# A change to a kernel

A Trainium2 kernel in raw Bass. Each change is traced through the code before it is run; then its result is given, and at the end why.

## The inputs

From the reference program:

~~~python
D_MODEL = 1024
BATCH = 1
SEQ = 256
DEPTH = 1
CHUNK = 64
CONV_K = 4
GDN_HEADS = D_MODEL // 128
GDN_DK = 128
GDN_DV = 128
GDN_QK = GDN_HEADS * GDN_DK
GDN_V = GDN_HEADS * GDN_DV
GDN_CONV_CH = 2 * GDN_QK + GDN_V
SSD_P = 64
SSD_HEADS = D_MODEL // SSD_P
SSD_G = 2
SSD_N = 128
SSD_INNER = SSD_HEADS * SSD_P
SSD_BC = SSD_G * SSD_N
SSD_CONV_CH = SSD_INNER + 2 * SSD_BC
MIX_WIDTH = GDN_V + SSD_INNER
IN_WIDTH = GDN_CONV_CH + GDN_V + 2 * GDN_HEADS + SSD_INNER + SSD_CONV_CH + SSD_HEADS
N_EXPERTS = 32
TOP_K = 4
D_FF = D_MODEL
SWIGLU_ALPHA = 1.702
SWIGLU_LIMIT = 7.0
EXPERT_BLOCK = 128
EPS = 1e-6
_first_inputs = first_inputs
_narrow_inputs = first_inputs
NSA_HEADS = 8
NSA_KV_GROUPS = 2
NSA_HEADS_PER_GROUP = NSA_HEADS // NSA_KV_GROUPS
NSA_HEAD_DIM = 64
CMP_BLOCK = 32
CMP_STRIDE = 16
CMP_RATIO = CMP_BLOCK // CMP_STRIDE
CMP_HIDDEN = 256
SLC_BLOCK = 64
SLC_TOPK = 16
WINDOW = 512
Q_BLOCK = 128
GLA_HEADS = 4
GLA_KEY_DIM = 64
GLA_VAL_DIM = 128
GLA_RANK = 16
def setup_inputs(seed=0):
    out = dict(first_inputs(seed))
    for name, value in second_inputs(seed + 1).items():
        if name != "x":
            out[name + "_2"] = value
    return out
def setup_inputs(seed=0):
    import zlib
    import numpy as np
    out = dict(_drawn_inputs(seed))
    spreads = {}
    factors = {'ssd_d': 8.0,
     'g_mix_2': 8.0,
     'cmp_pos_k_2': 38.218,
     'cmp_w1_k_2': 4.803,
     'cmp_b1_k_2': 64.0,
     'cmp_w2_k_2': 4.559,
     'cmp_b2_k_2': 64.0,
     'cmp_pos_v_2': 33.275,
     'cmp_b1_v_2': 33.64,
     'cmp_b2_v_2': 33.611,
     'gla_b_a_2': 8.0,
     'gla_norm_g_2': 8.0,
     'g_ffn_2': 5.455,
     'b_grp_2': 64.0,
     'b_exp_2': 24.296,
     'g_final_2': 8.287}
    for name, (base, spread) in spreads.items():
        noise = np.random.default_rng([zlib.crc32(name.encode()), seed]).standard_normal(out[name].shape)
        drawn = base * np.exp(spread * noise) if base else spread * noise
        out[name] = jnp.asarray(drawn.astype(out[name].dtype))
    for name, factor in factors.items():
        out[name] = (out[name] * factor).astype(out[name].dtype)
    return out
~~~

## The kernel

This version passes the check below. Parts that the changes do not touch are left out, as marked.

~~~python
import concourse.bass as bass
from concourse import mybir
from contextlib import ExitStack
import math
F32 = mybir.dt.float32
I32 = mybir.dt.int32
ALU = mybir.AluOpType
ACT = mybir.ActivationFunctionType
X_AXIS = mybir.AxisListType.X
P = 128
D = 1024
T = 2
KD = D // P
EPS = 1e-6
BIG = 1e30
SLOTS = 6
SLOT = 4096
NE = 32
CAP = 64
class Chain:
    def __init__(self, eng, sem):
        self.eng, self.sem, self.n = eng, sem, 0
# ... lines 23 to 29 left out
def program(nc, a, out):
    V, A, G, M = nc.vector, nc.scalar, nc.gpsimd, nc.tensor
# ... lines 32 to 35 left out
    def sem(name):
        if cleared:
            return cleared.pop(0)
        made.append(ctx.enter_context(nc.semaphore(name)))
        return made[-1]
# ... lines 41 to 56 left out
    ident = sb("ident", [P, P])
# ... lines 58 to 67 left out
    ps = ctx.enter_context(nc.psum_tensor("ps", [P, 8, 512], F32))
    def ar(at, *dims):
        n = math.prod(dims)
        assert at + n <= 25600, (at, dims)
        v = arena[:, at:at + n]
        if len(dims) == 1:
            return v
        names = "abcd"[:len(dims)]
        pat = f"p ({' '.join(names)}) -> p {' '.join(names)}"
        return v.rearrange(pat, **dict(zip(names, dims)))
# ... lines 78 to 81 left out
    x_res = ar(0, T, D)
    mix = ar(2048, T, 2 * D)
    c_v, c_a, c_g = Chain(V, sem("vector_order")), Chain(A, sem("scalar_order")), Chain(G, sem("gpsimd_order"))
    def vv(ins):
        return c_v(ins)
# ... lines 87 to 90 left out
    def bcast(ap, n):
        return ap.unsqueeze(len(ap.shape)).to_broadcast(list(ap.shape) + [n])
# ... lines 93 to 97 left out
    def cols(w, c0, n=512):
        return w[:, c0:c0 + n].rearrange("(k p) n -> p k n", p=P)
# ... lines 100 to 102 left out
    class Ring:
        def __init__(self, name):
            self.full = [sem(f"{name}_slot{s}_full") for s in range(SLOTS)]
            self.chunks, self.sent, self.used = [], 0, 0
# ... lines 107 to 178 left out
    with nc.Block() as block:
        @block.sync
        def _(sp):
# ... lines 182 to 187 left out
            at = 0
# ... lines 189 to 197 left out
        def _(pool):
# ... lines 199 to 205 left out
            gg(G.affine_select(out=ident[:, :], in_=ident[:, :], compare_op=ALU.not_equal, fill=1.0,
                               base=0, pattern=[[-1, P]], channel_multiplier=1))
            gg(G.affine_select(out=tri_le[:, :], in_=tri_le[:, :], compare_op=ALU.is_ge, fill=0.0,
                               base=0, pattern=[[1, P]], channel_multiplier=-1))
            G.affine_select(out=tri_lt[:, :], in_=tri_lt[:, :], compare_op=ALU.is_gt, fill=0.0,
                            base=0, pattern=[[1, P]], channel_multiplier=-1).then_inc(s_const, 1)
# ... lines 212 to 229 left out
        def _(act):
# ... lines 231 to 239 left out
            A.activation(rstd, ss, ACT.Sqrt, bias=eps_t, scale=1.0 / D).then_inc(s_ss, 1)
# ... lines 241 to 245 left out
            for t in range(T):
                act.wait_ge(s_hT, t + 1)
                for k2 in range(2):
                    A.activation(hT[:, 4 * k2:4 * k2 + 4, t * P:(t + 1) * P],
                                 ps[:, 4 + 2 * t + k2, :].rearrange("p (k m) -> p k m", k=4), ACT.Copy).then_inc(s_hTt, 1)
# ... lines 251 to 292 left out
    with nc.Block() as block:
# ... lines 294 to 341 left out
        def _(act):
# ... lines 343 to 353 left out
            A.activation(tmp24, tmp24, ACT.Ln, bias=1.0).then_inc(s_sp, 1)
# ... lines 355 to 367 left out
    x_tok = ar(6400, D)
# ... lines 369 to 394 left out
    with nc.Block() as block:
# ... lines 396 to 429 left out
        def _(act):
            def repeat_decays(t):
                A.activation(abc, bcast(dec[:, t, 8:24], P), ACT.Copy).then_inc(s_abc, 1)
            repeat_decays(0)
            for t in range(T):
# ... lines 435 to 445 left out
                A.activation(gss, gss, ACT.Sqrt, bias=eps_t, scale=1.0 / 512).then_inc(s_root3, 1)
        @block.vector
        def _(dve):
            for t in range(T):
# ... lines 450 to 465 left out
                V.tensor_tensor(xde.rearrange("p (h q) -> p h q", h=SH), xd, bcast(edec, SP_), ALU.mult).then_inc(s_m3, 1)
# ... lines 467 to 486 left out
                V.tensor_reduce(gss, ysq.rearrange("p (g n) -> p g n", g=2), X_AXIS, ALU.add).then_inc(s_var3, 1)
# ... lines 488 to 507 left out
    with nc.Block() as block:
# ... lines 509 to 548 left out
        def _(act):
# ... lines 550 to 558 left out
            for q in range(2):
                A.activation(rsT[:, 8 * q:8 * q + 8, :], rsT[:, 8 * q:8 * q + 8, :], ACT.Ln,
                             bias=(eps128_t, eps_t)[q]).then_inc(s_ln, 1)
            for q in range(2):
                act.wait_ge(s_ln, q + 1)
                A.activation(rsT[:, 8 * q:8 * q + 8, :], rsT[:, 8 * q:8 * q + 8, :], ACT.Exp, scale=-0.5).then_inc(s_len, 1)
# ... lines 565 to 609 left out
    with nc.Block() as block:
# ... lines 611 to 689 left out
        def _(act):
            def repeat_decays(t):
                A.activation(gbc, bcast(dec[:, t, 0:8], P), ACT.Copy).then_inc(s_gbc, 1)
            repeat_decays(0)
            for t in range(T):
# ... lines 695 to 698 left out
                A.activation(LM, LM, ACT.Exp, scale=-1.0).then_inc(s_ge, 1)
# ... lines 700 to 717 left out
                A.activation(oss, oss, ACT.Sqrt, bias=eps_t, scale=1.0 / P).then_inc(s_or, 1)
        @block.vector
        def _(dve):
            dve.wait_ge(s_gn, 16)
            for t in range(T):
# ... lines 723 to 744 left out
                V.tensor_tensor(Ug, banks(0, 2, GH, P), bcast(bt, P), ALU.mult).then_inc(s_gops, 1)
                dve.wait_ge(s_lm, 13 * t + 1)
                V.tensor_tensor(Xi, rep(ident[:, :], GH), LM, ALU.subtract).then_inc(s_xi, 1)
# ... lines 748 to 766 left out
                V.tensor_reduce(oss, osq, X_AXIS, ALU.add).then_inc(s_oss, 1)
# ... lines 768 to 778 left out
    rw = ar(14336, KD, NE)
    rb = ar(14592, NE)
    wo_t = ar(15616, 2 * 512)
    abias2 = ar(17408, 4, D)
    mods = ar(21504, 4, D)
    h2 = ar(2048, T, D)
    MAXP = T * P // CAP
    NI = MAXP * NE + 2
    slot_of = ar(13600, T, NI)
    gate_of = ar(13600 + T * NI, T, NI)
    iota_row = sb("iota_row", [P, 2, CAP])
# ... lines 790 to 811 left out
    ss2 = small[:, 224:226]
    s_p6 = sem("block6_parameters_loaded")
# ... lines 814 to 820 left out
    s_h2 = sem("second_normed_ready")
# ... lines 822 to 828 left out
    def dispatch_tables(dve, rank_bank):
        for t in range(T):
            vv(V.scalar_tensor_tensor(tmpe, ps[:, rank_bank, 32 * t:32 * t + 32], 1.0, sel[:, t, :], ALU.add, ALU.mult))
            for b in range(MAXP):
                vv(V.tensor_scalar(slot_of[:, t, b * NE:(b + 1) * NE], tmpe, -1.0 - b * CAP, None, ALU.add))
                if b:
                    vv(V.tensor_copy(gate_of[:, t, b * NE:(b + 1) * NE], gate_of[:, t, 0:NE]))
            vv(V.memset(slot_of[:, t, NI - 2:NI], -1.0))
            vv(V.memset(gate_of[:, t, NI - 2:NI], 0.0))
        vv(V.tensor_reduce(cmax[:, 0:1], ps[:, rank_bank, 64:96], X_AXIS, ALU.max))
        vv(V.tensor_scalar(cmax[:, 1:2], cmax[:, 0:1], float(CAP), 1.0, ALU.is_gt, ALU.add))
        for b in range(2, MAXP):
            vv(V.scalar_tensor_tensor(cmax[:, 1:2], cmax[:, 0:1], float(b * CAP), cmax[:, 1:2], ALU.is_gt, ALU.add))
        return V.tensor_copy(passes[0:1, 0:1], cmax[0:1, 1:2])
    def rank_matmuls(rank_bank):
        M.matmul(ps[:, rank_bank, 0:32], tri_lt[:, :], sel[:, 0, :])
        M.matmul(ps[:, rank_bank, 32:64], tri_lt[:, :], sel[:, 1, :], start=True, stop=False)
# ... lines 846 to 877 stand in the diff
                with sp.Fori(0, n - 1) as p:
                    load(0, p * items + items - 1)
                    with sp.Fori(0, items - 1) as q:
                        load(q + 1, p * items + items + q)
        def arrived(self, pe, s, i, k=KD, w=512):
# ... lines 883 to 914 stand in the diff
            G.memset(cb2, 0.0).then_inc(s_cz2, 1)
            gg(G.iota(iota_row[:, :, :], pattern=[[0, 2], [1, CAP]], base=0, channel_multiplier=0,
                      allow_small_or_imprecise_dtypes=True))
        @block.tensor
        def _(pe):
            pe.wait_ge(s_cb2, 1)
            for j in range(9):
                if j < 8:
                    if j >= 2:
                        pe.wait_ge(s_part, 4 + j - 1)
                    modulation_sums(pe, cb2, j % 2)
# ... lines 926 to 930 left out
                if j % 2 == 1 and j // 2 < 4:
                    i = j // 2
                    t, half = divmod(i, 2)
                    if i >= 2:
                        pe.wait_ge(s_mTt, i - 1)
                    for k in range(8):
                        last = M.transpose(ps[:, 4 + 2 * (i % 2) + k // 4, (k % 4) * P:(k % 4 + 1) * P],
                                           mix[:, t, (8 * half + k) * P:(8 * half + k + 1) * P], ident[:, :])
# ... lines 939 to 949 left out
            for t in range(T):
                pe.wait_ge(s_h2, t + 1)
                for k in range(KD):
                    last = M.transpose(ps[:, 4 + 2 * t + k // 4, (k % 4) * P:(k % 4 + 1) * P],
                                       h2[:, t, k * P:(k + 1) * P], ident[:, :])
# ... lines 955 to 964 left out
        def _(act):
            act.wait_ge(s_cz2, 1)
            A.activation(cb2[:, :, 0], convw[:, 156:164], ACT.Copy).then_inc(s_cb2, 1)
            for j in range(8):
# ... lines 969 to 976 left out
                t, half = divmod(i, 2)
                A.activation(mixT[:, 8 * half:8 * half + 8, t * P:(t + 1) * P],
                             banks(4 + 2 * (i % 2), 2, 8, P), ACT.Copy).then_inc(s_mTt, 1)
            for t in range(T):
                act.wait_ge(s_res, t + 1)
                A.activation(h2[:, t, :], x_res[:, t, :], ACT.Square, accum_out=ss2[:, t:t + 1]).then_inc(s_ss2, 1)
            act.wait_ge(s_ss2, 2)
            A.activation(ss2, ss2, ACT.Sqrt, bias=eps_t, scale=1.0 / D).then_inc(s_ss2, 1)
            for t in range(T):
                act.wait_ge(s_h2T, t + 1)
                for k2 in range(2):
                    A.activation(h2T[:, 4 * k2:4 * k2 + 4, t * P:(t + 1) * P],
                                 ps[:, 4 + 2 * t + k2, :].rearrange("p (k m) -> p k m", k=4), ACT.Copy).then_inc(s_h2Tt, 1)
            act.wait_ge(s_nm, 1)
            for t in range(T):
                A.activation(gate_of[:, t, 0:NE], lg[:, t, :], ACT.Exp, bias=nm[:, t:t + 1]).then_inc(s_el, 1)
        @block.vector
        def _(dve):
            dve.wait_ge(s_p6, 64)
            for j in range(8):
                dve.wait_ge(s_comb, 5 + j)
                i, half = divmod(j, 2)
                V.tensor_tensor(mods[:, i, 512 * half:512 * half + 512], ps[:, 2 + j % 2, :],
                                abias2[:, i, 512 * half:512 * half + 512], ALU.add).then_inc(s_modt, 1)
            dve.wait_ge(s_modt, 8)
            vv(V.scalar_tensor_tensor(mods[:, 2, :], mods[:, 2, :], 1.0, n2g, ALU.add, ALU.mult))
            dve.wait_ge(s_wout, 4)
            for t in range(T):
                vv(V.tensor_tensor(wo_t, banks(2 * t, 2, 1024), mods[:, 0, :], ALU.mult))
                V.tensor_tensor(x_res[:, t, :], x_res[:, t, :], wo_t, ALU.add).then_inc(s_res, 1)
                dve.wait_ge(s_res, t + 1)
# ... lines 1008 to 1015 stand in the diff
                select_top(dve, lg[:, t, :], 4, m8[:, t, :], sel[:, t, :], tmpe, s1)
            vv(V.tensor_tensor(selsum, sel[:, 0, :], sel[:, 1, :], ALU.add))
            V.tensor_scalar(nm, m8[:, :, 0], -1.0, None, ALU.mult).then_inc(s_nm, 1)
            dve.wait_ge(s_nm, 1)
            V.tensor_copy(gs, nm).then_inc(s_sel, 1)
            dve.wait_ge(s_el, 2)
            vv(V.tensor_tensor(gate_of[:, :, 0:NE], gate_of[:, :, 0:NE], sel, ALU.mult))
            vv(V.tensor_reduce(gs, gate_of[:, :, 0:NE], X_AXIS, ALU.add))
            vv(V.reciprocal(gs, gs))
            vv(V.tensor_tensor(gate_of[:, :, 0:NE], gate_of[:, :, 0:NE], bcast(gs, NE), ALU.mult))
            dve.wait_ge(s_rk, 1)
# ... lines 1027 to 1149 stand in the diff
        @block.tensor
        def _(pe):
            for t in range(T):
                last = M.transpose(ps[0:NE, 7, t * P:(t + 1) * P], gate_of[:, t, 0:NE], ident[:, :])
            last.then_inc(s_gT, 1)
        @block.scalar
        def _(act):
            act.wait_ge(s_gT, 1)
            A.activation(gT[0:NE, :], ps[0:NE, 7, 0:T * P], ACT.Copy).then_inc(s_gTt, 1)
    def start_acc(pe):
        pe.wait_ge(s_bdn, 16)
        pe.wait_ge(s_gTt, 1)
        for t in range(T):
            for d in range(2):
                M.matmul(ps[:, 2 * t + d, :], gT[0:NE, t * P:(t + 1) * P], bdn[0:NE, 512 * d:512 * d + 512],
                         start=True, stop=False, skip_group_check=True)
    experts(loads1, h2, start_acc)
# ... lines 1167 to 1217 left out
    with nc.Block() as block:
# ... lines 1219 to 1256 left out
        def _(act):
            for rnd in range(2):
                for t in range(T):
                    act.wait_ge(s_xr, 2 * rnd + t + 1)
                    A.activation(un[:, t, :], x_res[:, t, :], ACT.Square, accum_out=ss3[:, t:t + 1]).then_inc(s_fs, 1)
                act.wait_ge(s_fs, 2 * rnd + 2)
                A.activation(ss3, ss3, ACT.Sqrt, bias=eps_t, scale=1.0 / D).then_inc(s_fr, 1)
            for t in range(T):
                act.wait_ge(s_uT, t + 1)
                for k2 in range(2):
                    A.activation(uT[:, 4 * k2:4 * k2 + 4, t * P:(t + 1) * P],
                                 ps[:, 4 + 2 * t + k2, :].rearrange("p (k m) -> p k m", k=4), ACT.Copy).then_inc(s_uTt, 1)
# ... lines 1269 to 1276 left out
        def _(dve):
            g2m = mods[:, 3, :]
            for t in range(T):
                vv(V.tensor_tensor(acc_sb[:, t, :], banks(2 * t, 2, 1024), g2m, ALU.mult))
                V.tensor_tensor(x_res[:, t, :], x_res[:, t, :], acc_sb[:, t, :], ALU.add).then_inc(s_xr, 1)
            dve.wait_ge(s_p8, 32)
            for rnd in range(2):
                dve.wait_ge(s_fr, rnd + 1)
                vv(V.reciprocal(ss3, ss3))
                for t in range(T):
                    if rnd == 0:
                        V.scalar_tensor_tensor(x_res[:, t, :], x_res[:, t, :], ss3[:, t:t + 1], fg, ALU.mult, ALU.mult).then_inc(s_xr, 1)
                    else:
                        V.scalar_tensor_tensor(un[:, t, :], x_res[:, t, :], ss3[:, t:t + 1], mg, ALU.mult, ALU.mult).then_inc(s_un, 1)
# ... lines 1291 to 1310 left out
    S = ar(B + 3072, 2048)
# ... lines 1312 to 1364 left out
    with nc.Block() as block:
# ... lines 1366 to 1389 left out
        def _(pe):
            pe.wait_ge(s_p9, 128)
            M.transpose(ps[:, 6, 0:32], pos_rows[0:32, :], ident[0:32, 0:32]).then_inc(s_pT, 1)
# ... lines 1393 to 1429 left out
            M.transpose(ps[:, 5, 0:P], kdup, ident[:, :]).then_inc(s_kcT, 1)
# ... lines 1431 to 1433 left out
            for n, (t, br) in enumerate(UNITS):
# ... lines 1435 to 1437 left out
                for s in range(NH):
# ... lines 1439 to 1442 left out
                    at = score_at(s, Lk)
# ... lines 1444 to 1446 left out
                for part in range(parts_of(t, br)):
# ... lines 1448 to 1454 left out
                    else:
                        for i, s in enumerate(places):
                            for kt in range(t + 1):
                                at = (i * (t + 1) + kt) * P
# ... lines 1459 to 1465 left out
                    for i, s in enumerate(places):
# ... lines 1467 to 1470 left out
                        else:
                            c0 = C2.VS + 256 * (br - 1) + DH * g
                            for kt in range(t + 1):
                                at = (i * (t + 1) + kt) * P
# ... lines 1475 to 1478 left out
        def _(act):
# ... lines 1480 to 1484 left out
            A.activation(sg_nsa, z[:, :, C2.GATE:C2.GATE + 24], ACT.Sigmoid).then_inc(s_sg9, 1)
# ... lines 1486 to 1495 left out
            for n, (t, br) in enumerate(UNITS):
                Lk = DH if br == 0 else P * (t + 1)
                act.wait_ge(s_sm9, 2 * n + 2)
                A.activation(S[:, 0:NH * Lk], S[:, 0:NH * Lk], ACT.Exp, scale=DH ** -0.5).then_inc(s_ex, 1)
# ... lines 1500 to 1507 left out
        def _(dve):
# ... lines 1509 to 1553 left out
            for n, (t, br) in enumerate(UNITS):
# ... lines 1555 to 1577 left out
                V.tensor_tensor(sv, sv, bcast(rmax, Lk), ALU.subtract).then_inc(s_sm9, 1)
# ... lines 1579 to 1588 left out
                V.tensor_tensor(sv, sv, bcast(rsum, Lk), ALU.mult).then_inc(s_pr, 1)
# ... lines 1590 to 1598 left out
    LH, LK, LV, LR, SUB = 4, 64, 128, 16, 16
# ... lines 1600 to 1638 left out
    with nc.Block() as block:
# ... lines 1640 to 1690 left out
        def _(act):
# ... lines 1692 to 1698 left out
            A.activation(absx, absx, ACT.Ln, bias=1.0).then_inc(s_lae, 1)
            act.wait_ge(s_lb, 1)
            A.activation(bex, bex, ACT.Exp).then_inc(s_lbe, 1)
            for i in range(NSUB):
# ... lines 1703 to 1705 left out
                A.activation(kt[:, :, 0:L], kt[:, :, 0:L], ACT.Exp, scale=-1.0).then_inc(s_kee, 1)
            A.activation(silu_r, z[:, :, C2.GR:C2.GR + 512], ACT.Silu).then_inc(s_lr, 1)
            A.activation(z[:, :, C2.MA:C2.END], z[:, :, C2.MA:C2.END], ACT.Sigmoid).then_inc(s_lr, 1)
            for t in range(T):
                act.wait_ge(s_lsq, t + 1)
                A.activation(lss, lss, ACT.Sqrt, bias=eps_t, scale=1.0 / LV).then_inc(s_lrt, 1)
        @block.vector
        def _(dve):
# ... lines 1714 to 1738 left out
            for i in range(NSUB):
# ... lines 1740 to 1743 left out
                for hp in range(2):
                    at = 256 - SUB * (i + 1)
# ... lines 1746 to 1759 left out
            for t in range(T):
# ... lines 1761 to 1764 left out
                V.tensor_reduce(lss, osq2.rearrange("p (h v) -> p h v", h=LH), X_AXIS, ALU.add).then_inc(s_lsq, 1)
# ... lines 1766 to 1768 left out
                vv(V.tensor_tensor(oh, oh, bcast(lss, LV), ALU.mult))
# ... lines 1770 to 1796 left out
    s_n11 = sem("norm3_ready")
    s_nT = sem("norm3_transposed")
    s_nTt = sem("norm3_transposed_taken")
    s_l11 = sem("router2_logits_ready")
    s_g11 = sem("group_max_ready")
    s_e11 = sem("group_exponentials")
    s_m11 = sem("expert_max_ready")
    s_e12 = sem("expert_exponentials")
    s_s11 = sem("selection2_ready")
    s_k11 = sem("ranks2_ready")
    w_gt, w_up, w_d2 = a["w_gate_2"][0], a["w_up_2"][0], a["w_down_2"][0]
    def gate_up_down2(q):
# ... lines 1809 to 1815 stand in the diff
            sp.dma_start(rw2[:, :, 0:4], a["w_grp_2"][0].rearrange("(k p) e -> p k e", p=P)).then_inc(s_p11, 16)
            sp.dma_start(rw2[:, :, 4:36], a["w_exp_2"][0].rearrange("(k p) e -> p k e", p=P)).then_inc(s_p11, 16)
            sp.dma_start(rb2_[:, 0:4], row_everywhere(a["b_grp_2"][0])).then_inc(s_p11, 16)
            sp.dma_start(rb2_[:, 4:36], row_everywhere(a["b_exp_2"][0])).then_inc(s_p11, 16)
            sp.dma_start(fgn, row_everywhere(a["g_ffn_2"][0])).then_inc(s_p11, 16)
            loads2.load_first(sp, rb2)
        @block.tensor
        def _(pe):
            for i, o in enumerate((o_nsa, o_gla)):
                for t in range(T):
                    for k in range(4):
                        last = M.transpose(ps[:, 2 * i + k // 2, (k % 2) * 256 + t * P:(k % 2) * 256 + (t + 1) * P],
                                           o[:, t, k * P:(k + 1) * P], ident[:, :])
# ... lines 1829 to 1838 left out
            for t in range(T):
                pe.wait_ge(s_mxr, t + 1)
                for k in range(KD):
                    last = M.transpose(ps[:, 2 * t + k // 4, (k % 4) * P:(k % 4 + 1) * P], mx[:, t, k * P:(k + 1) * P], ident[:, :])
# ... lines 1843 to 1851 left out
            for t in range(T):
                pe.wait_ge(s_n11, t + 1)
                for k in range(KD):
                    last = M.transpose(ps[:, 2 * t + k // 4, (k % 4) * P:(k % 4 + 1) * P], h2b[:, t, k * P:(k + 1) * P], ident[:, :])
# ... lines 1856 to 1866 left out
        def _(act):
# ... lines 1868 to 1873 left out
            for t in range(T):
                act.wait_ge(s_r11, t + 1)
                A.activation(mx[:, t, :], x_res[:, t, :], ACT.Square, accum_out=ss3[:, t:t + 1]).then_inc(s_q11, 1)
            act.wait_ge(s_q11, 2)
            A.activation(ss3, ss3, ACT.Sqrt, bias=eps_t, scale=1.0 / D).then_inc(s_q11, 1)
# ... lines 1879 to 1882 left out
            for t in range(T):
                A.activation(gexp[:, t, :], lg2[:, t, 0:4], ACT.Exp, bias=gneg[:, t:t + 1]).then_inc(s_e11, 1)
            act.wait_ge(s_m11, 1)
            for t in range(T):
                A.activation(gate_of[:, t, 0:NE], lgm[:, t, :], ACT.Exp, bias=nm[:, t:t + 1]).then_inc(s_e12, 1)
        @block.vector
        def _(dve):
# ... lines 1890 to 1896 left out
            for t in range(T):
                V.tensor_tensor(x_res[:, t, :], x_res[:, t, :], banks(4 + 2 * t, 2, D), ALU.add).then_inc(s_r11, 1)
# ... lines 1899 to 1901 left out
            for t in range(T):
                V.scalar_tensor_tensor(h2b[:, t, :], x_res[:, t, :], ss3[:, t:t + 1], fgn, ALU.mult, ALU.mult).then_inc(s_n11, 1)
# ... lines 1904 to 1939 left out
    def expert_pairs(loads, x_tok, acc_start):
        KH = 4
        NP = NE // 2
        xgT, sg, y, yT = ar(7168, KD, P), ar(8192, 512), ar(8704, KH, P), ar(9216, KH, P)
        y2 = ar(9728, 2, 512)
        onehot, gated, GT = ar(12800, T, P), ar(13056, T, P), ar(13312, T, P)
        name, s_done = loads.name, loads.s_done
        s_one = sem(f"{name}_onehot_ready")
        s_gat = sem(f"{name}_gated_ready")
        s_xg = sem(f"{name}_gathered")
        s_xgt = sem(f"{name}_gathered_taken")
        s_sig = sem(f"{name}_silu_ready")
        s_y = sem(f"{name}_hidden_ready")
        s_yT = sem(f"{name}_hidden_transposed")
        s_yTt = sem(f"{name}_hidden_transposed_taken")
        s_GT = sem(f"{name}_gated_transposed")
        s_GTt = sem(f"{name}_gated_transposed_taken")
        s_y2 = sem(f"{name}_result_taken")
        with nc.Block() as block:
# ... lines 1959 to 1962 left out
            def _(pe):
                def gather(i):
                    pe.wait_ge(s_one, i + 1)
                    for k in range(KD):
                        for t in range(T):
                            last = M.matmul(ps[:, 6 + k // 4, (k % 4) * P:(k % 4 + 1) * P], x_tok[:, t, k * P:(k + 1) * P],
                                            onehot[:, t, :], start=(t == 0), stop=(t == T - 1))
                    last.then_inc(s_xg, 1)
# ... lines 1971 to 1973 left out
                with pe.Fori(0, n) as p:
                    with pe.Fori(0, NP) as q:
                        i = p * NP + q
                        pe.wait_ge(s_xgt, i + 1)
                        for which in range(2):
# ... lines 1979 to 1983 left out
                            last.then_inc(s_done, 1)
                        gather(i + 1)
                        pe.wait_ge(s_y, i + 1)
                        for k in range(KH):
                            last = M.transpose(ps[:, 5, k * P:(k + 1) * P], y[:, k, :], ident[:, :])
                        last.then_inc(s_yT, 1)
                        pe.wait_ge(s_gat, i + 1)
                        pe.wait_ge(s_xgt, i + 2)
                        for t in range(T):
                            last = M.transpose(ps[:, 6, t * P:(t + 1) * P], gated[:, t, :], ident[:, :])
                        last.then_inc(s_GT, 1)
                        w = [loads.arrived(pe, 4 + j, i, 4, 1024) for j in range(2)]
                        pe.wait_ge(s_yTt, i + 1)
# ... lines 1997 to 2001 left out
                        last.then_inc(s_done, 1)
                        pe.wait_ge(s_GTt, i + 1)
                        pe.wait_ge(s_y2, i * 2 + 2)
                        for t in range(T):
                            for d in range(2):
                                M.matmul(ps[:, 2 * t + d, :], GT[:, t, :], y2[:, d, :], start=False, stop=False,
                                         skip_group_check=True)
                M.matmul(ps[:, 7, 0:P], ident[:, :], ident[:, :]).then_inc(s_GT, 1)
            @block.scalar
            def _(act):
                def take_gathered(i):
                    act.wait_ge(s_xg, i + 1)
                    A.activation(xgT, banks(6, 2, KD, P), ACT.Copy).then_inc(s_xgt, 1)
                take_gathered(0)
                n = act.value_load(passes[0:1, 0:1], min_val=1, max_val=MAXP)
                with act.Fori(0, n) as p:
                    with act.Fori(0, NP) as q:
                        i = p * NP + q
                        act.wait_ge(s_done, i * 3 + 1)
                        A.activation(sg, ps[:, 4, :], ACT.Silu).then_inc(s_sig, 1)
                        act.wait_ge(s_done, i * 3 + 2)
                        take_gathered(i + 1)
                        act.wait_ge(s_yT, i + 1)
                        A.activation(yT, ps[:, 5, :].rearrange("p (k m) -> p k m", k=KH), ACT.Copy).then_inc(s_yTt, 1)
                        act.wait_ge(s_GT, i + 1)
                        A.activation(GT, ps[:, 6, 0:2 * P].rearrange("p (t m) -> p t m", t=T), ACT.Copy).then_inc(s_GTt, 1)
                        act.wait_ge(s_done, i * 3 + 3)
                        for d in range(2):
                            A.activation(y2[:, d, :], ps[:, (4, 7)[d], :], ACT.Copy).then_inc(s_y2, 1)
            @block.vector
            def _(dve):
                def make_onehot(i):
                    for t in range(T):
                        for j in range(2):
                            ins = V.tensor_scalar(onehot[:, t, halves[j]], iota_row[:, 0, :], slot_of[:, t, bass.ds(i * 2 + j, 1)],
                                                  None, ALU.is_equal)
                    ins.then_inc(s_one, 1)
                make_onehot(0)
                n = dve.value_load(passes[0:1, 0:1], min_val=1, max_val=MAXP)
                with dve.Fori(0, n) as p:
                    with dve.Fori(0, NP) as q:
                        i = p * NP + q
                        dve.wait_ge(s_done, i * 3 + 1)
# ... lines 2045 to 2049 left out
                        ins.then_inc(s_gat, 1)
                        dve.wait_ge(s_done, i * 3 + 2)
                        dve.wait_ge(s_sig, i + 1)
                        V.tensor_tensor(y.rearrange("p a b -> p (a b)"), ps[:, 5, :], sg, ALU.mult).then_inc(s_y, 1)
# ... lines 2054 to 2061 left out
    with nc.Block() as block:
# ... lines 2063 to 2069 left out
        def _(act):
            for t in range(T):
                act.wait_ge(s_r13, t + 1)
                A.activation(fin[:, t, :], x_res[:, t, :], ACT.Square, accum_out=ss3[:, t:t + 1]).then_inc(s_q13, 1)
            act.wait_ge(s_q13, 2)
            A.activation(ss3, ss3, ACT.Sqrt, bias=eps_t, scale=1.0 / D).then_inc(s_q13, 1)
        @block.vector
        def _(dve):
            for t in range(T):
                V.tensor_tensor(x_res[:, t, :], x_res[:, t, :], banks(2 * t, 2, D), ALU.add).then_inc(s_r13, 1)
# ... lines 2080 to 2082 left out
            for t in range(T):
                V.scalar_tensor_tensor(fin[:, t, :], x_res[:, t, :], ss3[:, t:t + 1], gfin, ALU.mult, ALU.mult).then_inc(s_f13, 1)
# ... lines 2085 to 2098 left out
~~~

## The check

Each version is built for the chip and then run in the instruction-level simulator with its race detector on. The run must end, and the outputs must be finite and agree with the reference within bounds. A version can fail by a data race, a semaphore race, a deadlock, NaN or inf, wrong values, a read of memory that it has not written, or a refusal by the build. The simulator fills memory that was never written with NaN and refuses most reads of bytes that still belong to an earlier tile.

## Change 1, to the kernel above

~~~diff
--- before.py
+++ after.py
@@ -846,32 +846,23 @@
         M.matmul(ps[:, rank_bank, 32:64], ones[:, :], sel[:, 0, :], start=False, stop=True)
         return M.matmul(ps[:, rank_bank, 64:96], ones[:, :], selsum)
     class ExpertLoads:
-        def __init__(self, name, chunks, bias=None):
-            self.name, self.chunks, self.bias = name, chunks, bias
+        def __init__(self, name, chunks, per_done):
+            self.name, self.chunks, self.per_done = name, chunks, per_done
+            self.steps = SLOTS // per_done
             self.full = [sem(f"{name}_slot{s}_full") for s in range(SLOTS)]
-            self.s_done = sem(f"{name}_gate_up_or_down_multiplied")
-            self.s_bias = sem(f"{name}_bias_loaded") if bias else None
-            self.bias_t = ar(5120, 2, 512)
-        def load_bias(self, sp, e):
-            for which in range(2):
-                for j in range(2):
-                    sp.dma_start(self.bias_t[halves[j], which, :],
-                                 self.bias(e, which, j).partition_broadcast(CAP)).then_inc(self.s_bias, 16)
+            self.s_done = sem(f"{name}_slots_multiplied")
         def load_first(self, sp, ring):
             for n in range(len(ring.chunks) - SLOTS, len(ring.chunks)):
                 sp.wait_ge(*ring.chunks[n][2])
                 s = n % SLOTS
                 src, k, w = self.chunks(0)[s]
                 sp.dma_start(slot(s, k, w), src).then_inc(self.full[s], 16)
-        def load_rest(self, sp, items, biases_used=None):
+        def load_rest(self, sp, items):
             n = sp.value_load(passes[0:1, 0:1], min_val=1, max_val=MAXP)
             def load(item, base):
                 for s, (src, k, w) in enumerate(self.chunks(item)):
-                    sp.wait_ge(self.s_done, base * 3 + s // 2 + 1)
+                    sp.wait_ge(self.s_done, base * self.steps + s // self.per_done + 1)
                     sp.dma_start(slot(s, k, w), src).then_inc(self.full[s], 16)
-                    if biases_used and s == 3:
-                        sp.wait_ge(biases_used, base * 2 + 2)
-                        self.load_bias(sp, item)
             with sp.Fori(0, items - 1) as q:
                 load(q + 1, q)
             with sp.If(n > 1):
@@ -883,32 +874,34 @@
             pe.wait_ge(self.full[s], i * 16 + 16)
             return slot(s, k, w)
     halves = [slice(CAP * j, CAP * (j + 1)) for j in range(2)]
+    def by_stripe(v):
+        return v.rearrange("p (k q) -> p q k", k=KD)
     def one(w, e):
         return w[e] if isinstance(e, int) else w[bass.ds(e, 1)].rearrange("o r c -> (o r) c")
     w_gu, w_dn, b_gu = a["moe_w_gu"][0], a["moe_w_down"][0], a["moe_b_gu"][0]
     def gate_up_down(e):
-        gu, dn = one(w_gu, e), one(w_dn, e)
-        return [(cols(gu, 512 * j), KD, 512) for j in range(4)] + [(cols(dn, 512 * j), KD, 512) for j in range(2)]
-    def gu_bias(e, which, j):
-        at = 1024 * which + 512 * j
-        if isinstance(e, int):
-            return b_gu[e, at:at + 512]
-        return b_gu[bass.ds(e, 1), at:at + 512].rearrange("o n -> (o n)")
-    loads1 = ExpertLoads("experts1", gate_up_down, gu_bias)
+        gu = one(w_gu, e).rearrange("(p k) n -> p k n", k=KD)
+        dn = one(w_dn, e)
+        return ([(gu[:, 2 * j:2 * j + 2, :], 2, 2048) for j in range(4)]
+                + [(dn[512 * j:512 * j + 512, :].rearrange("(k p) n -> p k n", p=P), 4, 1024) for j in range(2)])
+    loads1 = ExpertLoads("experts1", gate_up_down, 1)
     bdn = ar(17408, D)
+    bias_all = ar(5120, 512)
     s_bdn = sem("down_bias_loaded")
+    s_bgu = sem("gate_up_biases_loaded")
     with nc.Block() as block:
         @block.sync
         def _(sp):
             sp.dma_start(abias2.rearrange("p a b -> p (a b)"), row_everywhere(a["ada_b"][0][2 * D:6 * D])).then_inc(s_p6, 16)
             sp.dma_start(n2g, row_everywhere(a["norm2_g"][0])).then_inc(s_p6, 16)
-            sp.dma_start(rw, a["router_w"][0].rearrange("(k p) e -> p k e", p=P)).then_inc(s_p6, 16)
+            sp.dma_start(rw, a["router_w"][0].rearrange("(p k) e -> p k e", p=P)).then_inc(s_p6, 16)
             sp.dma_start(rb, row_everywhere(a["router_b"][0])).then_inc(s_p6, 16)
             ra.load(sp, len(ra.chunks))
             sp.wait_ge(s_modt, 8)
             sp.dma_start(bdn[0:NE, :], a["moe_b_down"][0]).then_inc(s_bdn, 16)
             sp.wait_ge(s_mT, 4)
-            loads1.load_bias(sp, 0)
+            for g in range(4):
+                sp.dma_start(bias_all[32 * g:32 * g + 32, :], b_gu[:, 512 * g:512 * g + 512]).then_inc(s_bgu, 16)
             loads1.load_first(sp, ra)
         @block.gpsimd
         def _(pool):
@@ -1008,8 +1001,10 @@
             dve.wait_ge(s_ss2, 3)
             vv(V.reciprocal(ss2, ss2))
             for t in range(T):
-                vv(V.scalar_tensor_tensor(h2[:, t, :], x_res[:, t, :], ss2[:, t:t + 1], mods[:, 2, :], ALU.mult, ALU.mult))
-                V.tensor_tensor(h2[:, t, :], h2[:, t, :], mods[:, 1, :], ALU.add).then_inc(s_h2, 1)
+                vv(V.scalar_tensor_tensor(wo_t, x_res[:, t, :], ss2[:, t:t + 1], mods[:, 2, :], ALU.mult, ALU.mult))
+                vv(V.tensor_tensor(by_stripe(h2[:, t, :]), wo_t.rearrange("p (q k) -> p q k", k=KD),
+                                   mods[:, 1, :].rearrange("p (q k) -> p q k", k=KD), ALU.add))
+                V.tensor_copy(ss2[:, t:t + 1], ss2[:, t:t + 1]).then_inc(s_h2, 1)
             dve.wait_ge(s_lg, 1)
             vv(V.tensor_tensor(lg, ps[:, 0, 0:64].rearrange("p (t e) -> p t e", t=T), rep(rb, T), ALU.add))
             for t in range(T):
@@ -1027,123 +1022,169 @@
             vv(dispatch_tables(dve, 1))
     def experts(loads, x_tok, acc_start):
         KH = 4
-        xgT, tg, tu, sg = ar(7168, KD, CAP), ar(8192, 512), ar(8704, 512), ar(9216, 512)
-        y, yT, y2 = ar(9728, KH, P), ar(10752, KH, P), ar(11776, 512)
-        onehot, gated, GT = ar(12800, T, CAP), ar(13056, T, P), ar(13312, T, P)
-        name, s_done, bias_t = loads.name, loads.s_done, loads.bias_t
+        NP = NE // 2
+        UN = 4
+        xgT = (ar(7168, KD, P), ar(8192, KD, P))
+        tg, tu, sg, y = ar(9216, 512), ar(9728, 512), ar(10240, 512), ar(10752, 512)
+        yT, y2 = ar(11264, KH, P), ar(11776, 512)
+        onehot, gated, GT = ar(12800, T, P), ar(13056, T, P), ar(13312, T, P)
+        bsel = ar(5632, 4, CAP)
+        pick, quarter = ar(4096, 36), ar(4136, 4)
+        name, s_done = loads.name, loads.s_done
         s_one = sem(f"{name}_onehot_ready")
         s_gat = sem(f"{name}_gated_ready")
+        s_bs = sem(f"{name}_bias_selector_ready")
         s_xg = sem(f"{name}_gathered")
         s_xgt = sem(f"{name}_gathered_taken")
-        s_bb = sem(f"{name}_biases_added")
         s_g = sem(f"{name}_gate_clamped")
         s_sig = sem(f"{name}_sigmoid_ready")
+        s_v = sem(f"{name}_up_steps")
         s_y = sem(f"{name}_hidden_ready")
         s_yT = sem(f"{name}_hidden_transposed")
         s_yTt = sem(f"{name}_hidden_transposed_taken")
         s_GT = sem(f"{name}_gated_transposed")
         s_GTt = sem(f"{name}_gated_transposed_taken")
         s_y2 = sem(f"{name}_result_taken")
-        s_v = sem(f"{name}_product_ready")
         with nc.Block() as block:
             @block.sync
             def _(sp):
-                loads.load_rest(sp, NE, s_bb)
+                loads.load_rest(sp, NE)
             @block.tensor
             def _(pe):
-                def gather(i):
-                    pe.wait_ge(s_one, i + 1)
-                    for k in range(KD):
+                def gather_half(half, bank):
+                    for k4 in range(4):
+                        k = 4 * half + k4
                         for t in range(T):
-                            last = M.matmul(ps[:, 6, k * CAP:(k + 1) * CAP], x_tok[:, t, k * P:(k + 1) * P], onehot[:, t, :],
-                                            start=(t == 0), stop=(t == T - 1))
+                            last = M.matmul(ps[:, bank, k4 * P:(k4 + 1) * P], x_tok[:, t, k * P:(k + 1) * P],
+                                            onehot[:, t, :], start=(t == 0), stop=(t == T - 1))
                     last.then_inc(s_xg, 1)
+                def scatter():
+                    for t in range(T):
+                        for j in range(2):
+                            last = M.matmul(ps[:, 2 * t + j, :], GT[halves[j], t, :], y2[halves[j], :], start=False, stop=False,
+                                            skip_group_check=True)
+                    return last
                 acc_start(pe)
-                gather(0)
+                pe.wait_ge(s_one, 1)
+                for half in range(2):
+                    gather_half(half, 6 + half)
+                pe.wait_ge(s_bgu, 64)
                 n = pe.value_load(passes[0:1, 0:1], min_val=1, max_val=MAXP)
                 with pe.Fori(0, n) as p:
-                    with pe.Fori(0, NE) as q:
-                        i = p * NE + q
-                        pe.wait_ge(s_xgt, i + 1)
-                        for which in range(2):
-                            w = [loads.arrived(pe, 2 * which + j, i) for j in range(2)]
-                            for k in range(KD):
+                    with pe.Fori(0, NE // UN) as q:
+                        for u in range(UN):
+                            i = p * NE + q * UN + u
+                            buf, ee = u // 2, u % 2
+                            pe.wait_ge(s_bs, i + 1)
+                            pe.wait_ge(s_GTt, i + 1)
+                            for which in range(2):
                                 for j in range(2):
-                                    last = M.matmul(ps[halves[j], 4 + which, :], xgT[:, k, :], w[j][:, k, :],
-                                                    start=(k == 0), stop=(k == KD - 1))
-                            last.then_inc(s_done, 1)
-                        gather(i + 1)
-                        pe.wait_ge(s_y, i + 1)
-                        for k in range(KH):
-                            last = M.transpose(ps[:, 7, k * P:(k + 1) * P], y[:, k, :], ident[:, :])
-                        last.then_inc(s_yT, 1)
-                        pe.wait_ge(s_gat, i + 1)
-                        pe.wait_ge(s_xgt, i + 2)
-                        for t in range(T):
-                            last = M.transpose(ps[:, 6, t * P:(t + 1) * P], gated[:, t, :], ident[:, :])
-                        last.then_inc(s_GT, 1)
-                        w = [loads.arrived(pe, 4 + j, i) for j in range(2)]
-                        pe.wait_ge(s_yTt, i + 1)
-                        for k in range(2 * KH):
-                            for j in range(2):
-                                last = M.matmul(ps[halves[j], 4, :], yT[:, k % KH, halves[k // KH]], w[j][:, k, :],
-                                                start=(k == 0), stop=(k == 2 * KH - 1))
-                        last.then_inc(s_done, 1)
-                        pe.wait_ge(s_GTt, i + 1)
-                        pe.wait_ge(s_y2, i + 1)
-                        for t in range(T):
-                            for j in range(2):
-                                M.matmul(ps[:, 2 * t + j, :], GT[halves[j], t, :], y2[halves[j], :], start=False, stop=False,
-                                         skip_group_check=True)
+                                    M.matmul(ps[halves[j], 4 + which, :], bsel[:, 2 * which + j, :], bias_all,
+                                             start=True, stop=False)
+                            if ee == 0:
+                                pe.wait_ge(s_xgt, i + 2)
+                            for s in range(4):
+                                w = loads.arrived(pe, s, i, 2, 2048)
+                                for k2 in range(2):
+                                    k = 2 * s + k2
+                                    for which in range(2):
+                                        for j in range(2):
+                                            at = 1024 * which + 512 * j
+                                            last = M.matmul(ps[halves[j], 4 + which, :], xgT[buf][:, k, CAP * ee:CAP * ee + CAP],
+                                                            w[:, k2, at:at + 512], start=False, stop=(k == KD - 1))
+                                last.then_inc(s_done, 1)
+                            if ee == 0:
+                                pe.wait_ge(s_one, p * NP + q * (UN // 2) + buf + 2)
+                            pe.wait_ge(s_y2, i + 1)
+                            gather_half(ee, 6)
+                            scatter()
+                            pe.wait_ge(s_y, i + 1)
+                            for k in range(KH):
+                                last = M.transpose(ps[:, 7, k * P:(k + 1) * P], y[:, k * P:(k + 1) * P], ident[:, :])
+                            last.then_inc(s_yT, 1)
+                            pe.wait_ge(s_gat, i + 1)
+                            for t in range(T):
+                                last = M.transpose(ps[:, 5, t * P:(t + 1) * P], gated[:, t, :], ident[:, :])
+                            last.then_inc(s_GT, 1)
+                            pe.wait_ge(s_xgt, i + 3)
+                            pe.wait_ge(s_yTt, i + 1)
+                            for k in range(2 * KH):
+                                if k % KH == 0:
+                                    w = loads.arrived(pe, 4 + k // KH, i, KH, 1024)
+                                for j in range(2):
+                                    last = M.matmul(ps[halves[j], 6, :], yT[:, k % KH, halves[k // KH]],
+                                                    w[:, k % KH, 512 * j:512 * j + 512],
+                                                    start=(k == 0), stop=(k == 2 * KH - 1))
+                                if k % KH == KH - 1:
+                                    last.then_inc(s_done, 1)
+                pe.wait_ge(s_GTt, n * NE + 1)
+                pe.wait_ge(s_y2, n * NE + 1)
+                scatter()
                 M.matmul(ps[:, 7, 0:P], ident[:, :], ident[:, :]).then_inc(s_GT, 1)
             @block.scalar
             def _(act):
-                def take_gathered(i):
-                    act.wait_ge(s_xg, i + 1)
-                    A.activation(xgT, ps[:, 6, :].rearrange("p (k m) -> p k m", k=KD), ACT.Copy).then_inc(s_xgt, 1)
-                take_gathered(0)
+                for half in range(2):
+                    act.wait_ge(s_xg, half + 1)
+                    A.activation(xgT[0][:, 4 * half:4 * half + 4, :], ps[:, 6 + half, :].rearrange("p (k m) -> p k m", k=4),
+                                 ACT.Copy).then_inc(s_xgt, 1)
                 n = act.value_load(passes[0:1, 0:1], min_val=1, max_val=MAXP)
                 with act.Fori(0, n) as p:
-                    with act.Fori(0, NE) as q:
-                        i = p * NE + q
-                        act.wait_ge(s_g, i + 1)
-                        A.activation(sg, tg, ACT.Sigmoid, scale=1.702).then_inc(s_sig, 1)
-                        take_gathered(i + 1)
-                        act.wait_ge(s_yT, i + 1)
-                        A.activation(yT, ps[:, 7, :].rearrange("p (k m) -> p k m", k=KH), ACT.Copy).then_inc(s_yTt, 1)
-                        act.wait_ge(s_GT, i + 1)
-                        A.activation(GT, ps[:, 6, 0:2 * P].rearrange("p (t m) -> p t m", t=T), ACT.Copy).then_inc(s_GTt, 1)
-                        act.wait_ge(s_done, i * 3 + 3)
-                        A.activation(y2, ps[:, 4, :], ACT.Copy).then_inc(s_y2, 1)
+                    with act.Fori(0, NE // UN) as q:
+                        for u in range(UN):
+                            i = p * NE + q * UN + u
+                            buf, ee = u // 2, u % 2
+                            act.wait_ge(s_g, i + 1)
+                            A.activation(sg, tg, ACT.Sigmoid, scale=1.702).then_inc(s_sig, 1)
+                            act.wait_ge(s_xg, i + 3)
+                            A.activation(xgT[1 - buf][:, 4 * ee:4 * ee + 4, :], ps[:, 6, :].rearrange("p (k m) -> p k m", k=4),
+                                         ACT.Copy).then_inc(s_xgt, 1)
+                            act.wait_ge(s_GT, i + 1)
+                            A.activation(GT, ps[:, 5, 0:2 * P].rearrange("p (t m) -> p t m", t=T), ACT.Copy).then_inc(s_GTt, 1)
+                            act.wait_ge(s_done, i * 6 + 6)
+                            A.activation(y2, ps[:, 6, :], ACT.Copy).then_inc(s_y2, 1)
             @block.vector
             def _(dve):
-                def make_onehot(i):
+                def make_onehot(pair):
                     for t in range(T):
-                        ins = V.tensor_scalar(onehot[:, t, :], iota_row[:, 0, :], slot_of[:, t, bass.ds(i, 1)], None, ALU.is_equal)
+                        for j in range(2):
+                            ins = V.tensor_scalar(onehot[:, t, halves[j]], iota_row[:, 0, :], slot_of[:, t, bass.ds(pair * 2 + j, 1)],
+                                                  None, ALU.is_equal)
                     ins.then_inc(s_one, 1)
+                def select_bias(e):
+                    V.tensor_scalar(bsel, bcast(quarter, CAP), pick[:, bass.ds(e, 1)], None, ALU.mult).then_inc(s_bs, 1)
                 make_onehot(0)
+                V.memset(y2, 0.0).then_inc(s_y2, 1)
+                V.memset(GT, 0.0).then_inc(s_GTt, 1)
+                vv(V.tensor_tensor(pick[:, 0:32], ident[:, 0:32], ident[:, 32:64], ALU.add))
+                vv(V.tensor_tensor(pick[:, 0:32], pick[:, 0:32], ident[:, 64:96], ALU.add))
+                vv(V.tensor_tensor(pick[:, 0:32], pick[:, 0:32], ident[:, 96:128], ALU.add))
+                vv(V.tensor_copy(pick[:, 32:36], pick[:, 0:4]))
+                vv(V.tensor_reduce(quarter, ident[:, :].rearrange("p (g e) -> p g e", g=4), X_AXIS, ALU.add))
+                select_bias(0)
                 n = dve.value_load(passes[0:1, 0:1], min_val=1, max_val=MAXP)
                 with dve.Fori(0, n) as p:
-                    with dve.Fori(0, NE) as q:
-                        i = p * NE + q
-                        dve.wait_ge(s_done, i * 3 + 1)
-                        dve.wait_ge(loads.s_bias, i * 64 + 64)
-                        V.tensor_tensor(tg, ps[:, 4, :], bias_t[:, 0, :], ALU.add).then_inc(s_bb, 1)
-                        dve.wait_ge(s_bb, i * 2 + 1)
-                        V.tensor_scalar(tg, tg, 7.0, None, ALU.min).then_inc(s_g, 1)
-                        make_onehot(i + 1)
-                        for t in range(T):
-                            ins = V.tensor_scalar(gated[:, t, :], iota_row.rearrange("p a b -> p (a b)"), slot_of[:, t, bass.ds(i, 1)],
-                                                  gate_of[:, t, bass.ds(i, 1)], ALU.is_equal, ALU.mult)
-                        ins.then_inc(s_gat, 1)
-                        dve.wait_ge(s_done, i * 3 + 2)
-                        V.tensor_tensor(tu, ps[:, 5, :], bias_t[:, 1, :], ALU.add).then_inc(s_bb, 1)
-                        dve.wait_ge(s_bb, i * 2 + 2)
-                        V.tensor_scalar(tu, tu, 7.0, -7.0, ALU.min, ALU.max).then_inc(s_v, 1)
-                        dve.wait_ge(s_sig, i + 1)
-                        V.tensor_tensor(tg, tg, sg, ALU.mult).then_inc(s_v, 1)
-                        dve.wait_ge(s_v, i * 2 + 2)
-                        V.scalar_tensor_tensor(y.rearrange("p a b -> p (a b)"), tu, 1.0, tg, ALU.add, ALU.mult).then_inc(s_y, 1)
+                    with dve.Fori(0, NE // UN) as q:
+                        for u in range(UN):
+                            i = p * NE + q * UN + u
+                            if u % 2 == 0:
+                                dve.wait_ge(s_xg, i + 2)
+                                make_onehot(p * NP + q * (UN // 2) + u // 2 + 1)
+                            dve.wait_ge(s_done, i * 6 + 1)
+                            select_bias(q * UN + u + 1)
+                            for t in range(T):
+                                ins = V.tensor_scalar(gated[:, t, :], iota_row.rearrange("p a b -> p (a b)"), slot_of[:, t, bass.ds(i, 1)],
+                                                      gate_of[:, t, bass.ds(i, 1)], ALU.is_equal, ALU.mult)
+                            ins.then_inc(s_gat, 1)
+                            dve.wait_ge(s_done, i * 6 + 4)
+                            V.tensor_scalar(tg, ps[:, 4, :], 7.0, None, ALU.min).then_inc(s_g, 1)
+                            V.tensor_scalar(tu, ps[:, 5, :], 7.0, -7.0, ALU.min, ALU.max).then_inc(s_v, 1)
+                            dve.wait_ge(s_v, i * 2 + 1)
+                            V.scalar_tensor_tensor(tu, tu, 1.0, tg, ALU.add, ALU.mult).then_inc(s_v, 1)
+                            dve.wait_ge(s_sig, i + 1)
+                            dve.wait_ge(s_v, i * 2 + 2)
+                            V.tensor_tensor(y, tu, sg, ALU.mult).then_inc(s_y, 1)
+                            dve.wait_ge(s_yT, i + 1)
+                            V.tensor_copy(yT, ps[:, 7, :].rearrange("p (k m) -> p k m", k=KH)).then_inc(s_yTt, 1)
     gT = ar(15360, T * P)
     s_gT, s_gTt = sem("gates_transposed"), sem("gates_transposed_taken")
     with nc.Block() as block:
@@ -1809,7 +1850,7 @@
         pair = (2 * q, 2 * q + 1)
         return ([(cols(one(w_gt, e), 0), KD, 512) for e in pair] + [(cols(one(w_up, e), 0), KD, 512) for e in pair]
                 + [(one(w_d2, e).rearrange("(k p) n -> p k n", p=P), 4, 1024) for e in pair])
-    loads2 = ExpertLoads("experts2", gate_up_down2)
+    loads2 = ExpertLoads("experts2", gate_up_down2, 2)
     with nc.Block() as block:
         @block.sync
         def _(sp):
~~~

### Trace

1. The hunks, in order.
- `ExpertLoads`: `per_done` and `steps`; bias loading removed; the wait becomes `base * self.steps + s // self.per_done + 1`.
- Loads: weights as `(p k)` stripes, four `[2, 2048]` chunks and two `[4, 1024]`; `bias_all` at 5120; `s_bgu`; router weights also `(p k)`.
- Norm: result goes through `wo_t` into a striped `h2`; a `tensor_copy` of `ss2` signals `s_h2`.
- `experts`: unrolled by 4, gathers in pairs, biases through a selector matmul, scatter delayed by one item, banks 4 to 7 reassigned.
- `loads2` gets `per_done` 2.

2. Does the stripe layout agree everywhere? `by_stripe(h2)` sees `[p, q, k]` at column `k*128+q`, and the inputs hold feature `q*8+k` there. Chunk k of `h2` therefore puts feature `8q+k` on partition q after the transpose or gather. `router_w` and `gu` as `(p k)` put row `8p+k` at partition p, chunk k. They match. The sum over features is unchanged.

3. Is `h2` complete when `s_h2` rises? The striped add goes through `vv`, and the `tensor_copy` carrying `s_h2` follows on the same queue. The body of `Chain` is left out. An increment on a later Vector compute instruction covers earlier ones in any case: the queue is strict FIFO by the Trainium skill (TensorE page), and the passing `make_onehot` signals four writes by one increment. `wo_t` (15616 to 16640) was last read by the `x_res` add, which is closed by `dve.wait_ge(s_res, t + 1)`.

4. Arena words. `xgT` 7168–8192 and 8192–9216; `tg` 9216, `tu` 9728, `sg` 10240, `y` 10752, `yT` 11264, `y2` 11776–12288; `onehot` 12800–13056, `gated` to 13312, `GT` to 13568; `slot_of` from 13600. No overlap. `bias_all` 5120–5632 and `bsel` 5632–5888 lie in the old `bias_t` range. `pick` 4096–4132 and `quarter` 4136–4140 lie just past `h2` (2048–4096), in `mix`, whose transposes are over. Lines 790 to 811 are hidden, but the data this block visibly reads is elsewhere.

5. Bias values. `pick[p, e]` sums the four ident blocks, so it is 1 where p mod 32 is e. `quarter[p, g]` is 1 where p // 32 is g. Their product selects row `32g+e` of `bias_all`, loaded as columns `512g`. With `g = 2*which+j`, bank `4+which`, half j receives columns `1024*which+512*j`, the same columns as the weights. The last `select_bias` index is 28+3+1 = 32, inside 36 columns, and column 32 copies expert 0 for the next pass. PE waits `s_bgu` 64, four DMAs of 16.

6. Do the bias starts clear one another? Halves 0 and 1 occupy quadrants 0–1 and 2–3, which are separate zero regions by the Trainium skill (PSUM page). Later matmuls use `start=False` and accumulate. Each half and bank has one start.

7. `s_done`: four increments for gate/up plus two for down make 6, equal to `steps` = 6 // 1. The loader waits `6*base+s+1`; slot 0 of item 1 waits for 1, slot 5 for 6. ACT waits `6i+6`, Vector `6i+1` and `6i+4`. Experts2: steps 3, `s // 2`, three increments per item, as before.

8. Item 0. PE has `s_xg` = 2 from the two initial halves in banks 6 and 7; ACT makes `s_xgt` 2. PE waits `s_bs` 1, `s_GTt` 1 (memset), `s_xgt` 2. After the four slots it waits `s_one` 2; Vector made that after `s_xg` 2. Then `s_y2` 1 (memset), gather into bank 6 (`s_xg` 3), scatter of zeros. Vector makes `s_y` after `s_sig`; ACT has `s_g`. PE transposes into 7 and 5, waits `s_xgt` 3 before the down matmul reuses bank 6. Nothing waits backwards.

9. Middle, i = 5 (q 1, u 1, ee 1, buf 0). PE waits `s_GTt` 6 and `s_y2` 6, both after ACT's item 4. It reads `xgT[0]` columns 64–127; item 4 already waited `s_xgt` 6 for item 5's buffer. Its gather fills half 1 of `xgT[1]`; ACT waits `s_xg` 8, after PE has finished items 2 and 3 that read `xgT[1]`. Item 6 is even: Vector waits `s_xg` 8 before overwriting `onehot`. Closed.

10. Last item with n = 4: i = 127. The last extra pair is 64, slots 128 and 129; `NI` = 130 and both were memset to -1. After the loop PE waits `s_GTt` 129 and `s_y2` 129, then scatters item 127. The totals are 1 + 128.

11. Bank hazards.
- Bank 5: are gated transposes racing the `tu` read? `pe.wait_ge(s_y, i + 1)` follows that read; the next bias write waits `s_GTt` i+2.
- Bank 4: also covered by `s_y`.
- Bank 6: `s_y2` before the gather, `s_xgt` i+3 before down.
- Bank 7: Vector's `yT` copy is awaited through `s_yTt`.

12. Vector dependencies. `tu, tg` are read after `s_v` 2i+1, an increment on the `tu` instruction queued behind the `tg` one. `y` waits `s_v` 2i+2 and `s_sig`. Next item's `tg` follows `s_sig`; `y` is overwritten only after `s_yT`. `sg` is rewritten after `s_g` of the next item, which follows `y`. The `yT` rewrite waits `s_yT` i+1, queued after the previous down matmuls, and PE matmuls complete in order by the Trainium skill (TensorE page). `bsel` and `gated` rewrites wait `6i+1`, behind their readers.

13. Do two engines incrementing `s_y2` and `s_GTt` make a semaphore race? Vector's memset brings each to 1; PE waits for 1 before the work whose completion lets ACT increment. Ordered.

14. Function: `(up+1)*gate` then times sigmoid equals the old product. Down: slot 4 rows 0–511 pair with `halves[0]`, slot 5 with `halves[1]`, matching the hidden halves of `y`. Output columns `512*j` land in half j of bank 6, and scatter uses them for bank `2t+j`.

15. Operands: slots hold 2·2048 = 4·1024 = 4096 words; memsets and PSUM reads are on Vector or ScalarE; each matmul output is 512 fp32 wide. The unrolled bodies use more register expressions; the printed lines show no limit reached.

16. No fault has appeared. The riskiest new access is the reuse of bank 6 for gather and down, closed by `pe.wait_ge(s_xgt, i + 3)` and `pe.wait_ge(s_y2, i + 1)`. The residual risk is hidden allocation or builder limits. The forecast is a pass.

Verdict before the run: it passes the check (chance of passing: 85 in 100).

### Result

The version passed the check. It also gave the right result on a Trainium2 chip.

## Why change 1 passed

A near version failed with a data race:

~~~text
PsumBankConflict: PSUM bank conflict (core 0): Activation READ(ps) and the earlier DVE READ(ps) both use PSUM bank 7, partitions 0-31, and nothing orders them: the earlier instruction is DVE instruction #450 and engine Activation is only synchronized with DVE instructions through #449.
Prior Instruction I-3820 : DVE TensorCopy wait:S[experts1_hidden_transposed]>=R[DVE_tmp_3812] out=[dt.float32@arena_set+11520:[[25600, 128], [1, 256]]] in=[dt.float32@ps_set+3840:[[4096, 128], [1, 256]]]  update:S[experts1_hidden_transposed_taken]++1
[cut]
~~~

From that version to this one:

~~~diff
--- before.py
+++ after.py
@@ -1108,5 +1108,5 @@
                             last.then_inc(s_GT, 1)
                             pe.wait_ge(s_xgt, i + 3)
-                            pe.wait_ge(s_yTt, i * 2 + 2)
+                            pe.wait_ge(s_yTt, i + 1)
                             for k in range(2 * KH):
                                 if k % KH == 0:
@@ -1139,6 +1139,4 @@
                             A.activation(xgT[1 - buf][:, 4 * ee:4 * ee + 4, :], ps[:, 6, :].rearrange("p (k m) -> p k m", k=4),
                                          ACT.Copy).then_inc(s_xgt, 1)
-                            act.wait_ge(s_yT, i + 1)
-                            A.activation(yT[:, 0:2, :], ps[:, 7, 0:2 * P].rearrange("p (k m) -> p k m", k=2), ACT.Copy).then_inc(s_yTt, 1)
                             act.wait_ge(s_GT, i + 1)
                             A.activation(GT, ps[:, 5, 0:2 * P].rearrange("p (t m) -> p t m", t=T), ACT.Copy).then_inc(s_GTt, 1)
@@ -1187,5 +1185,5 @@
                             V.tensor_tensor(y, tu, sg, ALU.mult).then_inc(s_y, 1)
                             dve.wait_ge(s_yT, i + 1)
-                            V.tensor_copy(yT[:, 2:4, :], ps[:, 7, 2 * P:4 * P].rearrange("p (k m) -> p k m", k=2)).then_inc(s_yTt, 1)
+                            V.tensor_copy(yT, ps[:, 7, :].rearrange("p (k m) -> p k m", k=KH)).then_inc(s_yTt, 1)
     gT = ar(15360, T * P)
     s_gT, s_gTt = sem("gates_transposed"), sem("gates_transposed_taken")
~~~

Bank 7 is the tightest place. It holds the transposed hidden rows, and one engine now takes them all: after `dve.wait_ge(s_yT, i + 1)` comes `V.tensor_copy(yT, ps[:, 7, :]...)`, and PE's `pe.wait_ge(s_yTt, i + 1)` holds the down matmuls and, through PE's order, the next transposes.

The near version split that copy. Activation read columns 0 to 255 and Vector columns 256 to 511, each released by the same `s_yT` value, with nothing between them. The message fits: input offset 3840 is 7·512 + 256, output offset 11520 is 11264 + 256. Activation knew Vector only through #449, likely the `y` product behind `s_y`, and #450 is the copy. The Activation instruction is not named; it is likely the same item's half copy.

The deciding rule is that two engines may not use one bank and quadrant at once, reads against reads and disjoint columns included. The message applies it, and the Trainium skill (the PSUM page) states it as measured. The passing version ran right on the chip; the near version on a chip is not run.

Elsewhere, bank 6 passes from gather to down through `pe.wait_ge(s_xgt, i + 3)` and back through `pe.wait_ge(s_y2, i + 1)`.

The trace in hindsight. The forecast was right. Step 11 decided it: a bank-by-bank check that names Vector's `yT` copy as the bank 7 reader and `s_yTt` as the wait on it. It did not ask whether a second engine also reads bank 7; after the initial gather none does.

Step 15 is false in "each matmul output is 512 fp32 wide": the gather matmuls write 128 columns, `k4 * P:(k4 + 1) * P`, still inside one bank. Step 1 is false in calling all the weights `(p k)` stripes: only the gate and up weights are, and the two down chunks stay `(k p)`, which is the layout that step 14 relies on.

Recounted and right: 6 `s_done` per item, `s_xg` 8 at item 5, `NI` 130, final `s_GTt` and `s_y2` 129, selector index 32. Step 3 touched the left-out `Chain` body, and step 4 the left-out lines 790 to 811; the pass settles both, and the builder doubt in step 16.

To carry over. When a PSUM evacuation moves between engines or is split, list every engine that reads or writes that bank and quadrant, and find the wait that orders each pair, two readers of disjoint columns included.
